# A change to a kernel

A Trainium2 kernel in raw Bass. Each change is traced through the code before it is run; then its result is given, and at the end why.

## The inputs

From the reference program:

~~~python
D_MODEL = 1024
BATCH = 1
SEQ = 512
DEPTH = 2
N_MIX_HEADS = 16
HEAD_DIM = D_MODEL // N_MIX_HEADS
N_HEADS_DIL = 6
DILATED_PAIRS = ((128, 1), (512, 4), (2048, 16))
N_HEADS_DIFF = 4
DIFF_QK_DIM = HEAD_DIM // 2
N_HEADS_SB = 6
D_MIX = (N_HEADS_DIL + N_HEADS_DIFF + N_HEADS_SB) * HEAD_DIM
IN_SIZES = (N_HEADS_DIL * HEAD_DIM,) * 3 + (N_HEADS_DIFF * 2 * DIFF_QK_DIM,) * 2 + (N_HEADS_DIFF * HEAD_DIM,) + (N_HEADS_SB * HEAD_DIM,) * 3
D_IN = sum(IN_SIZES)
D_FF = 2816
Q_BLOCK = 128
NORM_EPS = 1e-6
N_NORMS = 6
D_MIX_2 = D_MODEL
HG_WIDTH = D_MIX_2 // 2
HG_HEAD_DIM = 128
HG_HEADS = HG_WIDTH // HG_HEAD_DIM
HG_CHUNK = 64
NSA_WIDTH = D_MIX_2 - HG_WIDTH
NSA_HEAD_DIM = 64
NSA_HEADS = NSA_WIDTH // NSA_HEAD_DIM
NSA_KV_GROUPS = 2
NSA_HPG = NSA_HEADS // NSA_KV_GROUPS
CMP_BLOCK = 32
CMP_STRIDE = 16
CMP_HIDDEN = 128
SLC_BLOCK = 64
SLC_TOPK = 16
SLC_LOCAL = 2
WINDOW = 512
Q_BLOCK_2 = 64
N_BUCKETS = 32
MAX_DISTANCE = 128
ALPHA = (2.0 * DEPTH) ** 0.25
def setup_inputs(seed=0):
    out = dict(first_inputs(seed))
    for name, value in second_inputs(seed + 1).items():
        if name != "x":
            out[name + "_2"] = value
    return out
def setup_inputs(seed=0):
    import zlib
    import numpy as np
    out = dict(_drawn_inputs(seed))
    spreads = {}
    factors = {'diff_subln_gain': 3.321,
     'hg_lb_param_2': 4.544,
     'hg_norm_w_2': 8.0,
     'cmp_pos_k_2': 64.0,
     'cmp_pos_v_2': 47.011,
     'rel_bias_2': 8.0}
    for name, (base, spread) in spreads.items():
        noise = np.random.default_rng([zlib.crc32(name.encode()), seed]).standard_normal(out[name].shape)
        drawn = base * np.exp(spread * noise) if base else spread * noise
        out[name] = __import__('jax').numpy.asarray(drawn.astype(out[name].dtype))
    for name, factor in factors.items():
        out[name] = (out[name] * factor).astype(out[name].dtype)
    return out
~~~

## The kernel

This version passes the check below. Parts that the changes do not touch are left out, as marked.

~~~python
from contextlib import ExitStack
import math
import numpy as np
import concourse.bass as bass
from concourse import mybir
F32 = mybir.dt.float32
F32R = mybir.dt.float32r
BF16 = mybir.dt.bfloat16
ALU = mybir.AluOpType
ACT = mybir.ActivationFunctionType
AX_X = mybir.AxisListType.X
P = 128
S = 512
NT = S // P
# ... lines 15 to 40 left out
class Layout:
    def __init__(self, tensor, width):
        self.tensor, self.width, self.at = tensor, width, 0
    def take(self, n):
        a = self.at
        self.at += n
        assert self.at <= self.width, (self.at, self.width)
        return self.tensor[:, a:self.at]
def triangle(a):
    return [0, 512, 896, 1152][a]
def build(nc, t):
    ctx = ExitStack()
    with ctx:
        bank = [ctx.enter_context(nc.psum_tensor(f"bank{i}", [P, 512], F32)) for i in range(8)]
        base = -(-nc.sbuf_base // 64) * 64
        def at(name, floats, shape, dt=F32):
            n = int(np.prod(shape[1:])) * (2 if dt == BF16 else 4)
            assert base + 4 * floats + n <= nc.sbuf_usable_end, name
            return nc.alloc_sbuf_tensor_at(name, shape, dt, offset=base + 4 * floats)
        xT = at("xT", 0, [P, KD, S])
        yT = at("yT", 4096, [P, KD, S])
        hH = at("hH", 8192, [P, KD, S], F32R)
        hL = at("hL", 12288, [P, KD, S], F32R)
        ring = at("ring", 16384, [P, NSLOT, WIDE])
        wH = at("wH", 18432, [P, NSLOT, WIDE], F32R)
        wL = at("wL", 20480, [P, NSLOT, WIDE], F32R)
        work = at("work", 22528, [P, 3072])
        small = at("small", 25600, [P, 512])
        mats = at("mats", 26112, [P, 7, P])
        matsb = at("matsb", 27008, [P, 2, P], BF16)
        M = 27136
        guH = at("guH", M, [P, KF, S], F32R)
        guL = at("guL", M + KF * S, [P, KF, S], F32R)
        early = at("early", 8192, [P, KD, S])
        spareH = at("spareH", M + (2 * KF - 4) * S, [P, WIDE], F32R)
        spareL = at("spareL", M + (2 * KF - 2) * S, [P, WIDE], F32R)
        gfull = at("gfull", M + 2 * KF * S, [P, 2, S])
        MW = ((nc.sbuf_usable_end - base) // 4 - M - S) // 16 * 16
        spH = at("spH", M + 16 * S, [P, 2, 1280], F32R)
        spL = at("spL", M + 16 * S + 2560, [P, 2, 1280], F32R)
        negR = at("negR", M + MW - 2 * P, [P, 2, P], F32R)
        acc = at("acc", M + MW, [P, S])[:, :]
        mix = at("mix", M, [P, MW])
        projT = mix[:, 0:16 * S].rearrange("p (c s) -> p c s", c=16)
        nsem = {}
        def sem(name):
            nsem[name] = ctx.enter_context(nc.semaphore(name))
            return nsem[name]
        slot_in = [sem(f"slot_in{i}") for i in range(NSLOT)]
        w_hi = sem("w_hi")
        w_lo = sem("w_lo")
        slots_done = sem("slots_done")
        xsq_ready = sem("xsq_ready")
        xsq_summed = sem("xsq_summed")
        acc_steps = sem("acc_steps")
        stat_ready = sem("stat_ready")
        g_scaled = sem("g_scaled")
        h_hi = sem("h_hi")
        gsteps = sem("gsteps")
        o_hi = sem("o_hi")
        tab_in = sem("tab_in")
        g_free = sem("g_free")
        span_in = sem("span_in")
        silu_ready = sem("silu_ready")
        sq_ready = sem("sq_ready")
        sq_used = sem("sq_used")
        ln_ready = sem("ln_ready")
        rs_ready = sem("rs_ready")
        t_ready = sem("t_ready")
        x_ready = sem("x_ready")
        h_ready = sem("h_ready")
        par_in = sem("par_in")
        par_ready = sem("par_ready")
        seq = sem("seq")
        io = sem("io")
        x_in = [sem(f"x_in{i}") for i in range(4)]
        bias_out = ctx.enter_context(nc.semaphore("bias_out"))
        r_steps = sem("r_steps")
        tp_free = sem("tp_free")
        vp_free = sem("vp_free")
        s_ready = sem("s_ready")
        p_max = sem("p_max")
        p_exp = sem("p_exp")
        p_rec = sem("p_rec")
        p_norm = sem("p_norm")
        p_second = sem("p_second")
        p_turn = sem("p_turn")
        p_back = sem("p_back")
        o_ready = sem("o_ready")
        o_taken = sem("o_taken")
        z_ready = sem("z_ready")
        z_abs = sem("z_abs")
        z_exp = sem("z_exp")
        z_ln = sem("z_ln")
        z_sp = sem("z_sp")
        z_cum = sem("z_cum")
        z_parts = sem("z_parts")
        z_w = sem("z_w")
        z_pv = sem("z_pv")
        d_sq = sem("d_sq")
        d_sum = sem("d_sum")
        d_rs = sem("d_rs")
        d_out = sem("d_out")
        y_done = sem("y_done")
        tile_done = sem("tile_done")
        early_out = sem("early_out")
        c_ready = sem("c_ready")
        w_in1 = sem("w_in1")
        win = sem("win")
        c_hid = sem("c_hid")
        c_act = sem("c_act")
        c_out = sem("c_out")
        c_done = sem("c_done")
        c_norm = sem("c_norm")
        c_zero = sem("c_zero")
        c_half = sem("c_half")
        c_turn = sem("c_turn")
        c_back = sem("c_back")
        f_act = sem("f_act")
        f_dve = sem("f_dve")
        k_turn = sem("k_turn")
        k_back = sem("k_back")
# ... lines 163 to 168 stand in the diff
        k_dec = sem("k_dec")
        a_ready = sem("a_ready")
        a_mask = sem("a_mask")
        u_ready = sem("u_ready")
        st_ready = sem("st_ready")
        ho_ready = sem("ho_ready")
        hsq = sem("hsq")
        hsum = sem("hsum")
        hrs = sem("hrs")
        hout = sem("hout")
        hmix = sem("hmix")
        silu_g = sem("silu_g")
        gate_ready = sem("gate_ready")
        sc = Layout(work, 3072)
        sq = sc.take(2 * S).rearrange("p (b s) -> p b s", b=2)
        lnv = sc.take(S)
        rs = sc.take(S)
        tmp = sc.take(2 * S).rearrange("p (b s) -> p b s", b=2)
        gnext = small[:, 344:352]
        rlog = small[:, 340:344]
        rcol = small[:, 336:340]
        NEG1, MEAN, HEAD_MEAN, NEG_FROM, IDENT, AFTER, MASK = range(7)
        onesD, blk64, negL, ident, negones = (mats[:, i, :] for i in (MEAN, HEAD_MEAN, NEG_FROM, IDENT, NEG1))
        def slot_sem(eng, n, i=0, per=0):
            eng.wait_ge(slot_in[n % NSLOT], i * (16 * per // NSLOT) + 16 * (n // NSLOT + 1))
        def landed(eng, n, i=0, per=0):
            eng.wait_ge(w_lo, i * per + (n + 1))
        spares = set()
        def parts_of(n, per=0):
            if per == 0 and n in spares:
                return spareH[:, :], spareL[:, :]
            return wH[:, n % NSLOT, :], wL[:, n % NSLOT, :]
        def product(eng, out, n, c0, c1, hi, lo, first, last, per=0):
            a, b = (v[:, c0:c1] for v in parts_of(n, per))
            eng.matmul(out, a, hi, start=first, stop=False)
            eng.matmul(out, a, lo, start=False, stop=False)
            return eng.matmul(out, b, hi, start=False, stop=last)
        def load(eng, n, src, width, i=0, per=0):
            if per or n >= NSLOT:
                eng.wait_ge(w_lo, i * per + (n - NSLOT + 1))
            eng.dma_start(ring[:, n % NSLOT, 0:width], src).then_inc(slot_in[n % NSLOT], 16)
        def stream(eng, layer, arr, first, count, n0, width):
            def src(k):
                return arr[bass.ds(layer, 1), bass.ds(k, 1), :, 0:width].rearrange("a b p n -> (a b p) n")
            loops = count // NSLOT
            if loops:
                with eng.Fori(0, loops) as i:
                    for k in range(NSLOT):
                        load(eng, n0 + k, src(i * NSLOT + (first + k)), width, i, NSLOT)
            for k in range(loops * NSLOT, count):
                load(eng, n0 + k, src(first + k), width)
        def stream_down(eng, layer, arr, first, n0):
            with eng.Fori(0, KD // 2) as i:
                for k in range(6):
                    w = DOWN[k % 3] * P
                    load(eng, n0 + k, arr[bass.ds(layer, 1), bass.ds(i * 6 + (first + k), 1), :, 0:w]
                         .rearrange("a b p n -> (a b p) n"), w, i, 6)
        def hi(eng, n, width=WIDE, i=0, per=0):
            if n >= total_slots[0]:
                return
            slot_sem(eng, n, i, per)
            if per or (n >= NSLOT and n not in spares):
                eng.wait_ge(slots_done, i * per + (n - NSLOT + 1))
            eng.activation(parts_of(n, per)[0][:, 0:width], ring[:, n % NSLOT, 0:width], ACT.Copy).then_inc(w_hi, 1)
        def lo(eng, n, width=WIDE, i=0, per=0):
            if n >= total_slots[0]:
                return
            eng.wait_ge(w_hi, i * per + (n + 1))
            h, l = parts_of(n, per)
            eng.tensor_tensor(l[:, 0:width], ring[:, n % NSLOT, 0:width], h[:, 0:width],
                              ALU.subtract).then_inc(w_lo, 1)
        total_slots = [3]
        widths = []
        def width(n):
            return widths[n] if n < len(widths) else WIDE
        def los(eng, a, b):
            for n in range(a, b):
                lo(eng, n, width(n))
        def add_squares(eng, r, m, i=0, per=0):
# ... lines 248 to 266 left out
        def pe_stat_in(eng, p, columns=False):
# ... lines 268 to 273 left out
        def act_root(eng, q, eps, on=6):
# ... lines 275 to 293 left out
        def rest(eng, h0, m, gains):
            eng.wait_ge(h_hi, h0 + m + 1)
            if gains is None:
                eng.tensor_tensor(hL[:, m, :], xT[:, m, :], hH[:, m, :], ALU.subtract).then_inc(h_ready, 1)
            else:
                eng.scalar_tensor_tensor(hL[:, m, :], xT[:, m, :], gains[:, m:m + 1], hH[:, m, :],
                                         ALU.mult, ALU.subtract).then_inc(h_ready, 1)
# ... lines 301 to 311 left out
        def dve_post(eng, q, n, g, h0=None, gains=None, b=None):
# ... lines 313 to 321 left out
        def pair_of(eng, n, h0, banks=(0, 2)):
# ... lines 323 to 330 left out
        def pe_ffn(eng, c, n0, h0, free, stat=None):
# ... lines 332 to 380 left out
        def act_y(eng, r, n1, per_tile, m, i=0, per=0):
# ... lines 382 to 384 left out
        def dve_y(eng, r, m, i=0, per=0):
# ... lines 386 to 394 left out
        def act_silu(eng, c, n0, stat=None):
# ... lines 396 to 450 left out
        def dve_ffn(eng, c, n0, scaled):
            steps = 3 if scaled else 2
            with eng.Fori(0, KF // 2) as i:
                for k in range(2):
# ... lines 455 to 471 left out
                    eng.tensor_tensor(at_l, full, at_h, ALU.subtract).then_inc(g_free, 1)
# ... lines 473 to 477 left out
        def pe_proj_T(eng, n0, a, z, banks, h0=None, stat=None):
# ... lines 479 to 502 left out
        def pe_late(eng, half):
            s, part = divmod(half, 2)
# ... lines 505 to 522 left out
        def pe_proj_N(eng, n0, banks, w=512, per=(2, 2, 2, 2), taken=None):
# ... lines 524 to 539 left out
        def dve_proj_N(eng, n0, banks, dst, w=512, slots=4, scale=None):
# ... lines 541 to 548 left out
        sc = Layout(mix, MW)
# ... lines 550 to 580 left out
        def pe_soft(eng):
# ... lines 582 to 626 left out
            for u in range(len(units) + LAG + 1):
# ... lines 628 to 637 left out
                for half in late_halves(u):
                    pe_late(eng, half)
            mean_square(1)
            z_pair(eng, 0, (1, 3, 2))
        def dve_soft(eng):
# ... lines 643 to 662 left out
            def take(pair):
                b = bank[HEADS_OUT][:, :]
                if pair < DIL // 2:
                    eng.wait_ge(o_hi, pair + 1)
                    eng.tensor_tensor(OUT_L[pair], b, OUT_H[pair], ALU.subtract).then_inc(o_taken, 1)
# ... lines 668 to 736 left out
        def pool_diff(eng):
            for n in range(2):
# ... lines 739 to 742 left out
                eng.tensor_tensor(OUT_L[m], dfull[:, n, :], OUT_H[m], ALU.subtract).then_inc(d_out, 1)
# ... lines 744 to 748 left out
        def z_pair(eng, pair, parts=(0, 1, 3, 2)):
# ... lines 750 to 799 left out
        def dve_stick(eng):
            def take(pair):
                eng.wait_ge(o_hi, DIL // 2 + pair + 1)
                eng.tensor_tensor(OUT_L[5 + pair], bank[7][:, :], OUT_H[5 + pair],
                                  ALU.subtract).then_inc(o_taken, 1)
# ... lines 805 to 808 left out
            for h in range(SB):
# ... lines 810 to 814 left out
                for n, b in enumerate(Z_ORDER):
# ... lines 816 to 821 left out
                    eng.tensor_tensor(low, sp, high, ALU.subtract).then_inc(z_parts, 1)
# ... lines 823 to 870 left out
        def pe_tile(eng, out, n0, per, m, made, parts_h, parts_l, qs=None):
# ... lines 872 to 886 left out
        def pe_early1(eng, m, qs=None):
# ... lines 888 to 1029 left out
        with nc.Fori(0, DEPTH) as layer:
            with nc.Block() as block:
# ... lines 1032 to 1075 left out
                    act_soft(act)
                    act_stick(act)
                    act_out1(act)
                    act_root(act, 3, EPS_RMS)
                    act_split(act, 8, gcol[:, 32:40], True)
                    act_ffn(act, 1, 2, n_ffn1, 4)
                    act_split(act, 16, gnext, True)
                    hi(act, n_next + 2)
                @block.vector
                def _(dve):
                    sum_x_squares(dve, 0)
                    dve.wait_ge(par_in, 64)
                    dve.tensor_scalar(ghalf, gcol, 0.5, None, ALU.mult).then_inc(seq, 1)
                    dve.tensor_tensor(lamprod, lam_in[:, 0:64].rearrange("p (a n) -> p a n", a=2),
                                      lam_in[:, 64:128].rearrange("p (a n) -> p a n", a=2), ALU.mult).then_inc(seq, 1)
                    dve.wait_ge(seq, 2)
                    dve.tensor_reduce(lamtmp[:, 0:2], lamprod, AX_X, ALU.add).then_inc(seq, 1)
                    dve.tensor_scalar(subg, subg, small[:, 99:100], None, ALU.mult).then_inc(seq, 1)
                    dve.wait_ge(seq, 4)
                    dve.wait_ge(rs_ready, 1)
                    dve.wait_ge(bias_out, 16)
                    dve_ffn(dve, 0, n_ffn0, True)
                    dve_ys(dve, 0)
                    dve_post(dve, 1, 0, ghalf[:, 8:16], 8, gcol[:, 16:24])
                    sum_x_squares(dve, 1)
                    dve.wait_ge(rs_ready, 3)
                    for j in range(T_FIRST):
                        dve_proj_T(dve, j)
                    dve.wait_ge(r_steps, 2)
                    dve_proj_N(dve, n_in + T_FIRST, V_BANKS[0], V1[:, :, 0:512], scale=rcol)
                    dve_proj_N(dve, n_in + T_FIRST + 4, V_BANKS[1], V1[:, :, 512:1024], scale=rcol)
                    dve.wait_ge(par_ready, 1)
                    dve.tensor_tensor(lamtmp[:, 4:5], lamtmp[:, 3:4], lamtmp[:, 2:3], ALU.subtract).then_inc(seq, 1)
                    dve.wait_ge(seq, 5)
                    dve.tensor_scalar(negcol, lamtmp[:, 4:5], lam_in[:, 128:129], None, ALU.subtract).then_inc(seq, 1)
                    dve.wait_ge(seq, 6)
                    dve.wait_ge(tab_in, 16)
                    dve_soft(dve)
                    dve_stick(dve)
                    dve_out1(dve)
                    dve_post(dve, 3, 8, gcol[:, 24:32], 16, gcol[:, 32:40])
                    sum_x_squares(dve, 2)
                    dve.wait_ge(rs_ready, 5)
                    dve_ffn(dve, 1, n_ffn1, True)
                    dve_ys(dve, 2)
                    dve_post(dve, 5, 16, ghalf[:, 40:48], 24, gnext)
                @block.gpsimd
                def _(pool):
                    pool_ffn(pool, n_ffn0)
                    los(pool, n_in + 2, n_out + 2)
                    pool_diff(pool)
                    los(pool, n_out + 2, n_ffn1 + 2)
                    pool_ffn(pool, n_ffn1)
                    lo(pool, n_next + 2)
            with nc.Block() as block:
                start_layer(block)
        HQ, HGT, NQ, KCM, VCM, KSL, KWI = 0, 4, 8, 12, 13, 14, 15
        yflat = yT[:, :, :].rearrange("p c s -> p (c s)")
        sc = Layout(mix, MW)
        sc.take(16 * S)
        forget_at = sc.at
        LF = sc.take(2048).rearrange("p (b n) -> p b n", b=NT)
        HV = sc.take(2048).rearrange("p (b n) -> p b n", b=NT)
        tab2 = mix[:, forget_at:forget_at + NSA * S].rearrange("p (h s) -> p h s", h=NSA)
        span_at = sc.at
        span = sc.take(1024)
        levels = sc.take(1024).bitcast(mybir.dt.int32)
        par = sc.take(64 + 128 + 1)
        posk, posv, w2k, w2v = par[:, 0:32], par[:, 32:64], par[:, 64:128], par[:, 128:192]
        gwcol = par[:, 192:193]
        g1, b1, g2, b2 = (small[:, 8 * n:8 * n + 8] for n in range(4))
        flags = sc.take(4)
        vg = sc.take(NT * VG).rearrange("p (b n) -> p b n", b=NT)
        gate = sc.take(NT * 24).rearrange("p (b n) -> p b n", b=NT)
        chid = sc.take(128).rearrange("p (k n) -> p k n", k=2)
        kcmp = sc.take(32)
        vcmp = sc.take(128)
        valid = sc.take(1)
        both_at = sc.at
        winK = sc.take(32 * NCMP).rearrange("p (i n) -> p i n", i=16)
        winV = sc.take(32 * NCMP).rearrange("p (i n) -> p i n", i=16)
        w1k = yflat[:, 0:2048].rearrange("p (i n) -> p i n", i=16)
        w1v = yflat[:, 2048:4096].rearrange("p (i n) -> p i n", i=16)
        sc.at = both_at
        kN = sc.take(2048).rearrange("p (b n) -> p b n", b=NT)
        kT = sc.take(2048).rearrange("p (h s) -> p h s", h=HG)
# ... lines 1162 to 1167 stand in the diff
        T1 = mix[:, t_at:t_at + 2048].rearrange("p (b n) -> p b n", b=NT)
        T2 = mix[:, t_at + 2048:t_at + 4096].rearrange("p (b n) -> p b n", b=NT)
        logA, logB = kT[:, 0, :], kT[:, 1, :]
        lbp0, lbp1 = T2[:, 2, :], T2[:, 3, :]
        E = yflat[:, 0:2048].rearrange("p (r n) -> p r n", r=2)
        QI = yflat[:, 3584:4096].rearrange("p (r s) -> p r s", r=4)
        KDE = yflat[:, 2048:3584].rearrange("p (b n) -> p b n", b=3)
        def wide(v):
            return v.unsqueeze(1).broadcast_to([P, NT, 512])
        def step(ins, count):
            ins.then_inc(count, 1)
        def dve_forget(eng):
            eng.wait_ge(slots_done, n_in2 + 3)
            step(eng.tensor_tensor(T1[:, 0, :], lbp1, lbp0, ALU.subtract), f_dve)
            dve_windows(eng, 1)
            eng.wait_ge(f_act, 3)
            step(eng.scalar_tensor_tensor(T1[:, 1, :], T1[:, 0, :], 0.0, T1[:, 1, :], ALU.max, ALU.add), f_dve)
            eng.wait_ge(f_dve, 2)
            step(eng.tensor_scalar(logB, T1[:, 1, :], flags[:, 1:2], None, ALU.mult), f_dve)
            step(eng.tensor_tensor(T1[:, 2, :], T1[:, 0, :], T1[:, 1, :], ALU.subtract), f_dve)
            eng.wait_ge(f_dve, 4)
            step(eng.tensor_scalar(logA, T1[:, 2, :], flags[:, 0:1], flags[:, 2:3], ALU.mult, ALU.add), f_dve)
            eng.wait_ge(f_dve, 5)
        def dve_forget_gates(eng):
            eng.wait_ge(f_act, 6)
            step(eng.scalar_tensor_tensor(T2, LF, 0.0, T1, ALU.min, ALU.subtract), f_dve)
            eng.wait_ge(f_dve, 6)
            step(eng.tensor_tensor(T2, T2, wide(logB), ALU.add), f_dve)
            eng.wait_ge(f_dve, 7)
            eng.wait_ge(c_hid, 1)
            step(eng.tensor_tensor(kN, T2, LF, ALU.subtract), f_dve)
            step(eng.tensor_tensor(T1, wide(logA), T2, ALU.subtract), f_dve)
            eng.wait_ge(f_dve, 9)
            step(eng.tensor_tensor(LF, wide(logA), T2, ALU.max), f_dve)
        def dve_forget_last(eng):
            eng.wait_ge(f_act, 10)
            eng.wait_ge(f_dve, 10)
            step(eng.tensor_tensor(LF, LF, T1, ALU.add), f_dve)
        def act_forget(eng, n):
            if n in (1, 2, 4, 5, 9):
                eng.wait_ge(f_act, n)
            if n == 0:
                eng.wait_ge(f_dve, 1)
                step(eng.activation(T1[:, 1, :], T1[:, 0, :], ACT.Abs), f_act)
            elif n == 1:
                step(eng.activation(T1[:, 1, :], T1[:, 1, :], ACT.Exp, scale=-1.0), f_act)
            elif n == 2:
                step(eng.activation(T1[:, 1, :], T1[:, 1, :], ACT.Ln, bias=1.0), f_act)
            elif n == 3:
                eng.wait_ge(f_dve, 5)
                eng.wait_ge(vp_free, 4)
                step(eng.activation(T1, LF, ACT.Abs), f_act)
            elif n == 4:
                step(eng.activation(T1, T1, ACT.Exp, scale=-1.0), f_act)
            elif n == 5:
                step(eng.activation(T1, T1, ACT.Ln, bias=1.0), f_act)
            elif n == 6:
                eng.wait_ge(f_dve, 9)
                step(eng.activation(T1, T1, ACT.Abs), f_act)
            elif n == 7:
                step(eng.activation(kN, kN, ACT.Exp), f_act)
            elif n == 8:
                eng.wait_ge(f_act, 7)
                step(eng.activation(T1, T1, ACT.Exp, scale=-1.0), f_act)
            elif n == 9:
                step(eng.activation(T1, T1, ACT.Ln, bias=1.0), f_act)
        def dve_windows(eng, kind):
            if kind == 0:
                eng.wait_ge(tp_free, 2)
            for dst, j, pos_ in ((winK, KCM, posk), (winV, VCM, posv))[kind:kind + 1]:
                for g in range(2):
                    lo = g * DH
                    src = projT[lo:lo + DH, j, :].rearrange("p (n i) -> p i n", i=16)
                    for odd in range(2):
                        out = dst[odd * DH:(odd + 1) * DH, :, g * NCMP:(g + 1) * NCMP]
                        for half in range(2):
                            at_pos = pos_[lo:lo + DH, 16 * half + odd:16 * half + odd + 15:2]
                            eng.tensor_tensor(out[:, 8 * half:8 * half + 8, :],
                                              src[:, odd:odd + 15:2, half:half + NCMP],
# ... lines 1247 to 1251 left out
            eng.wait_ge(tp_free, 3)
            for kind, (w1, src) in enumerate(((w1k, winK), (w1v, winV))):
                for i in range(16):
                    mm = eng.matmul(bank[0][:, kind * 64:kind * 64 + 2 * NCMP], w1[:, i, :], src[:, i, :],
                                    start=(i == 0), stop=(i == 15), skip_group_check=True)
            mm.then_inc(c_hid, 1)
        def pe_compress_out(eng):
            eng.wait_ge(c_act, 1)
            for g in range(2):
                eng.matmul(bank[6][g * DH:(g + 1) * DH, 0:NCMP], w2k, chid[:, 0, g * NCMP:(g + 1) * NCMP],
                           start=True, stop=True, skip_group_check=True)
            for r in range(4):
                g = r % 2
                mm = eng.matmul(bank[7][32 * r:32 * r + NCMP, 0:DH], chid[:, 1, g * NCMP:(g + 1) * NCMP], w2v,
                                start=True, stop=True, skip_group_check=True)
            mm.then_inc(c_out, 1)
        def act_compress(eng):
            eng.wait_ge(c_hid, 1)
            eng.activation(chid[:, :, 0:2 * NCMP],
                           bank[0][:, 0:128].rearrange("p (k n) -> p k n", k=2)[:, :, 0:2 * NCMP],
                           ACT.Gelu_apprx_tanh).then_inc(c_act, 1)
        def dve_compress(eng):
            eng.wait_ge(c_out, 1)
            eng.tensor_copy(kcmp[:, 0:NCMP], bank[6][:, 0:NCMP]).then_inc(c_done, 1)
            for r in range(4):
                rows_g = slice(32 * r, 32 * r + NCMP)
                eng.tensor_copy(vcmp[rows_g, 0:DH], bank[7][rows_g, 0:DH]).then_inc(c_done, 1)
        T2_ORDER = (KCM, VCM, HQ, HQ + 1, HQ + 2, HQ + 3, HGT, HGT + 1, HGT + 2, HGT + 3,
                    KSL, KWI, NQ, NQ + 1, NQ + 2, NQ + 3)
        T2_SLOT = (0, 1, 2, 7, 8, 9, 10, 11, 12, 13, 22, 23, 24, 25, 26, 27)
        T2_EARLY = 10
        K_BANKS, SUF_BANKS = (1, 3, 4, 5), (6, 7, 0)
        def turn_bank(j):
            return 6 if j >= T2_EARLY else 7 if j == 2 else T_BANKS[j % 2]
        def act_turn(eng, j):
            eng.wait_ge(slots_done, n_in2 + T2_SLOT[j] + 1)
            p = T2_ORDER[j]
            eng.activation(projT[:, p, :], bank[turn_bank(j)][:, :], ACT.Copy,
                           scale=-DH ** -0.5 if NQ <= p < NQ + 4 else 1.0).then_inc(tp_free, 1)
        def pe_turn(eng, j, kcs=range(KD)):
            n = n_in2 + T2_SLOT[j]
            if 0 in kcs:
                if j > 2:
                    eng.wait_ge(tp_free, j if j >= T2_EARLY else j - 1)
                landed(eng, n)
            for kc in kcs:
                mm = product(eng, bank[turn_bank(j)][:, :], n, kc * P, (kc + 1) * P,
                             hH[:, kc, :], hL[:, kc, :], kc == 0, kc == KD - 1)
            if KD - 1 in kcs:
                mm.then_inc(slots_done, 1)
        def pe_hgrn_turn(eng):
            eng.wait_ge(f_act, 8)
            for h in range(HG):
                for b in range(NT):
                    mm = eng.transpose(bank[K_BANKS[h]][:, b * P:(b + 1) * P], kN[:, b, h * P:(h + 1) * P], ident)
                mm.then_inc(k_turn, 1)
        def pe_hgrn_suffix(eng):
            eng.wait_ge(f_dve, 11)
            eng.wait_ge(c_done, 5)
            eng.wait_ge(tp_free, 9)
            eng.wait_ge(span_in, 16)
            for b in range(3):
                eng.matmul(bank[SUF_BANKS[b]][:, :], mats[:, AFTER, :], LF[:, b, :],
                           start=True, stop=True).then_inc(suf_ready, 1)
        def act_hgrn_turn(eng):
            for h in range(HG):
                eng.wait_ge(k_turn, h + 1)
                if h == 0:
                    eng.wait_ge(f_dve, 10)
                eng.activation(kT[:, h, :], bank[K_BANKS[h]][:, :], ACT.Copy).then_inc(k_back, 1)
        def act_hgrn_suffix(eng):
            for b in range(3):
                eng.wait_ge(suf_ready, b + 1)
                eng.activation(KDE[:, b, :], bank[SUF_BANKS[b]][:, :], ACT.Exp).then_inc(suf_exp, 1)
        def dve_hgrn_keys(eng):
            for b in range(3):
# ... lines 1328 to 1333 stand in the diff
            eng.wait_ge(vp_free, 8)
            def decays(u):
# ... lines 1336 to 1344 stand in the diff
                eng.wait_ge(q_dec, 2 * u + 2)
                eng.wait_ge(k_dec, u + 1)
                if u:
                    eng.wait_ge(a_mask, 8 * u)
                for l in range(LEVELS):
                    eng.matmul(bank[2 + l // 4][:, (l % 4) * P:(l % 4 + 1) * P], KL[:, u % 2, l, :],
                               QR[:, u % 2, l, :], start=True, stop=True, skip_group_check=True)
                eng.matmul(bank[3][:, 3 * P:4 * P], kT[:, h, b * P:(b + 1) * P],
                           projT[:, HQ + h, b * P:(b + 1) * P], start=True, stop=True,
                           skip_group_check=True).then_inc(a_ready, 1)
            def mean_square(h):
                eng.wait_ge(hsq, h + 1)
                eng.wait_ge(st_ready, min(3 * h + 6, 12))
                if h == HG - 1:
                    eng.wait_ge(hrs, 2 * h - 1)
                eng.matmul(bank[7][:, :], onesD, sq[:, h % 2, :], start=True, stop=True).then_inc(hsum, 1)
            def update(u):
                h, b = divmod(u, NT)
                if b == NT - 1:
                    return
                if b == 0 and h >= 2:
                    eng.wait_ge(hrs, 2 * h - 3)
                n = 3 * h + b
                if n:
                    eng.wait_ge(st_ready, n)
                eng.matmul(bank[7][:, 0:P], KDE[:, b, h * P:(h + 1) * P], HV[:, b, h * P:(h + 1) * P],
                           start=True, stop=True).then_inc(u_ready, 1)
            def output(u):
                h, b = divmod(u, NT)
                eng.wait_ge(a_mask, 8 * u + 8)
                if b == 0 and h >= 2:
                    eng.wait_ge(hout, h - 1)
                o = bank[4 + h % 2][:, b * P:(b + 1) * P]
                mm = eng.matmul(o, HV[:, b, h * P:(h + 1) * P], scs[:, u % 2, :], start=True,
                                stop=(b == 0), skip_group_check=True)
                if b:
                    n = 3 * h + b - 1
                    eng.wait_ge(st_ready, n + 1)
                    mm = eng.matmul(o, ST[:, n % 4, :], QI[:, u % 4, :], start=False, stop=True,
                                    skip_group_check=True)
                mm.then_inc(ho_ready, 1)
            decays(0)
            for u in range(HU + 2):
                if u < HU:
                    if u + 1 < HU:
                        decays(u + 1)
                    scores(u)
                    if u >= 7 and u % NT == NT - 1:
                        mean_square(u // NT - 1)
                    update(u)
                if 1 <= u <= HU:
                    output(u - 1)
                if u < 2 * LATE2:
                    pe_turn(eng, T2_EARLY + u // 2, range(4 * (u % 2), 4 * (u % 2) + 4))
            mean_square(HG - 1)
        LATE2 = 16 - T2_EARLY
        def late2_done(u):
            return u // 2 - 1 if u % 2 == 0 and 1 <= u // 2 <= LATE2 else None
        def act_hgrn(eng):
            for u in range(HU + 4):
                if u < HU:
                    eng.wait_ge(dec_ready, u + 1)
                    if u >= 2:
                        eng.wait_ge(q_dec, 2 * u - 2)
                        eng.wait_ge(k_dec, u - 1)
                        eng.wait_ge(st_ready, (u - 1) // NT * 3 + min((u - 1) % NT, 3))
                    for half in range(2):
                        eng.activation(E[:, u % 2, half * 512:half * 512 + 512], bank[half][:, :],
                                       ACT.Exp).then_inc(dec_exp, 1)
                if u >= 2 and (u - 2) % NT == NT - 1 and u - 2 < HU:
                    h = (u - 2) // NT
                    eng.wait_ge(ho_ready, 4 * (h + 1))
                    eng.activation(sq[:, h % 2, :], bank[4 + h % 2][:, :], ACT.Square).then_inc(hsq, 1)
                if late2_done(u) is not None:
                    act_turn(eng, T2_EARLY + late2_done(u))
# ... lines 1420 to 1429 left out
        def dve_hgrn(eng):
            eng.wait_ge(k_back, 4)
# ... lines 1432 to 1457 left out
            for u in range(HU + 1):
                if u >= 8 and u % NT == 0:
                    head_out(u // NT - 2)
                if u < HU:
# ... lines 1462 to 1467 left out
                    for l in range(8):
                        at = (l % 4) * P
                        of, mine, into = (bank[2 + l // 4][:, at:at + P], levels[:, l * P:(l + 1) * P], scs[:, u % 2, :])
# ... lines 1471 to 1489 left out
        def pool_hgrn(eng):
            def gated(h, part):
# ... lines 1492 to 1499 left out
                else:
                    eng.wait_ge(hmix, 3 * h + 2)
                    eng.tensor_tensor(guH[:, HGT + h, :], full, guH[:, HQ + h, :], ALU.subtract).then_inc(hmix, 1)
            eng.wait_ge(k_back, 4)
# ... lines 1504 to 1512 left out
        sc.at = both_at
# ... lines 1514 to 1529 left out
        def cmp_slot(u, g):
            hp, i = divmod(u, NT)
            at = 64 * (i % 2) + 32 * g
            return pslot_c[:, hp % 2, i // 2, at:at + cw(i)]
# ... lines 1534 to 1611 left out
        def dve_nsa(eng):
# ... lines 1613 to 1615 left out
            def post(u):
# ... lines 1617 to 1625 left out
                at = 64 * (i % 2)
                both = pslot_c[:, hp % 2, i // 2, at:at + 64].rearrange("p (g n) -> p g n", g=2)[:, :, 0:cw(i)]
# ... lines 1628 to 1639 left out
            def take(hp):
                eng.wait_ge(o_hi, hp + 1)
                eng.tensor_tensor(hL[:, HG + hp, :], bank[7][:, :], hH[:, HG + hp, :], ALU.subtract).then_inc(o_taken, 1)
# ... lines 1643 to 1695 left out
        def dve_sum(eng, q, n1, per_tile, m, i=0, per=0):
# ... lines 1697 to 1702 left out
        def add_output(eng, q, m, i=0, per=0):
# ... lines 1704 to 1717 left out
        def dve_ln(eng, q, g, b, h0):
            eng.wait_ge(stat_ready, q + 1)
            for m in range(KD):
                eng.tensor_tensor(yT[:, m, :], yT[:, m, :], bank[6][:, :], ALU.subtract).then_inc(c_ready, 1)
# ... lines 1722 to 1736 left out
        with nc.Fori(0, DEPTH) as layer:
            with nc.Block() as block:
                @block.sync
                def _(sp):
# ... lines 1741 to 1750 left out
                    sp.dma_start(mix[:, span_at:span_at + 2048], t["table2"]).then_inc(span_in, 16)
# ... lines 1752 to 1762 left out
                @block.tensor
                def _(pe):
                    pe_turn(pe, 2)
                    pe_proj_N(pe, n_in2 + 3, (1, 3, 4, 5))
                    pe_compress(pe)
                    pe_turn(pe, 3)
                    pe_compress_out(pe)
                    for j in range(4, T2_EARLY - 1):
                        pe_turn(pe, j)
                    pe.wait_ge(vp_free, 4)
                    pe_hgrn_turn(pe)
                    pe_turn(pe, T2_EARLY - 1)
                    pe_hgrn_suffix(pe)
                    pe.wait_ge(k_back, HG)
                    pe_proj_N(pe, n_in2 + 14, (1, 3, 4, 5))
                    pe.wait_ge(tp_free, T2_EARLY)
                    pe.wait_ge(suf_exp, 3)
                    pe_proj_N(pe, n_vg, (6, 7, 0, 2), VG, VG_ROWS)
                    pe.wait_ge(vp_free, 12)
                    pe_hgrn(pe)
                    pe_nsa(pe)
                    pe_out(pe, n_out2, ln_free(0), [(hmix, 12), None, None, None]
                           + [(o_taken, 1 + pair) for pair in range(4)],
                           [guH[:, HQ + h, :] for h in range(HG)] + [hH[:, kc, :] for kc in range(HG, KD)],
                           [guH[:, HGT + h, :] for h in range(HG)] + [hL[:, kc, :] for kc in range(HG, KD)])
                    pe_layer_norm(pe, 0)
                    pe_ffn(pe, 0, n_ffn2, 8, ln_free(1))
                    pe_layer_norm(pe, 1)
                    pair_of(pe, n_next2, 16)
                @block.scalar
                def _(act):
                    for j in range(3):
                        act_turn(act, j)
                        if j:
                            hi(act, n_in2 + j + 2)
                    act.preload_act_table_set(EXP_LN)
                    for n in range(3):
                        act_forget(act, n)
                    act_hi(act, n_in2 + 5, 4)
                    for n in range(3, 6):
                        act_forget(act, n)
                    act_compress(act)
                    act.preload_act_table_set(EXP_LN)
                    for j in range(3, T2_EARLY):
                        act_turn(act, j)
                        hi(act, n_in2 + T2_SLOT[j] + 2)
                        if 5 <= j <= 8:
                            act_forget(act, j + 1)
                        if j == T2_EARLY - 2:
                            act_hgrn_turn(act)
                    act_hgrn_suffix(act)
                    act.wait_ge(tp_free, T2_EARLY)
                    for h in range(HG):
                        act.activation(projT[:, HGT + h, :], projT[:, HGT + h, :], ACT.Silu).then_inc(silu_g, 1)
                    act.preload_act_table_set(EXP_LN)
                    act_hi(act, n_in2 + 16, 8)
                    act.wait_ge(vp_free, 12)
                    act.activation(gate, vg[:, :, 256:280], ACT.Exp, scale=-1.0).then_inc(gate_ready, 1)
                    act_hgrn(act)
                    act_nsa(act)
                    for m in range(KD):
                        hi(act, n_out2 + m + 2)
                    act_ln(act, 0)
                    act_split(act, 0, None, False)
                    act_silu(act, 0, n_ffn2)
                    act_down(act, n_ffn2 + A, lambda m, i, per: None)
                    act_ln(act, 1)
                    act_split(act, 8, None, False)
                    hi(act, n_next2 + 2)
                @block.vector
                def _(dve):
                    dve.wait_ge(par_in, 80)
                    dve_windows(dve, 0)
                    dve_forget(dve)
                    dve_proj_N(dve, n_in2 + 3, (1, 3, 4, 5), LF)
                    dve_forget_gates(dve)
# ... lines 1839 to 1844 stand in the diff
                    dve.wait_ge(span_in, 16)
                    dve_hgrn(dve)
                    dve_nsa(dve)
                    for m in range(KD):
                        dve_sum(dve, 0, n_out2, 1, m)
                        add_output(dve, 0, m)
                    dve_ln(dve, 0, g1, b1, 8)
                    dve_ffn(dve, 0, n_ffn2, False)
                    dve_sum(dve, 1, n_ffn2 + A, 3, 0)
                    add_output(dve, 1, 0)
                    with dve.Fori(0, 3) as i:
                        for m in (1, 2):
                            dve_sum(dve, 1, n_ffn2 + A, 3, m, i, 2)
                            add_output(dve, 1, m, i, 2)
                    dve_sum(dve, 1, n_ffn2 + A, 3, KD - 1)
                    add_output(dve, 1, KD - 1)
                    dve_ln(dve, 1, g2, b2, 16)
                @block.gpsimd
                def _(pool):
                    los(pool, 3, n_in2 + 24)
                    pool_hgrn(pool)
                    los(pool, n_out2 + 2, n_ffn2 + 2)
                    pool_ffn(pool, n_ffn2)
                    lo(pool, n_next2 + 2)
            with nc.Block() as block:
                start_layer(block)
        with nc.Block() as block:
            @block.sync
            def _(sp):
                sp.dma_start(t["out"], xT[:, :, :]).then_inc(io, 16)
                sp.wait_ge(io, 16)
def alibi(n):
    return 2.0 ** (-8.0 * np.arange(1, n + 1, dtype=np.float32) / np.float32(n))
def constants():
    p = np.arange(P)[:, None]
    c = np.arange(S)[None, :]
    dist = p + (S - P) - c
    count = (dist <= 128).astype(np.int64) + (dist % 4 == 0) + (dist % 16 == 0)
    mult = np.where((dist >= 0) & (count > 0), count, 1)
    dil = [np.where((dist >= 0) & (count > 0), sl * dist - np.log(mult), BIG) for sl in alibi(DIL)]
    dif = [np.where(dist >= 0, sl * dist, BIG) for sl in alibi(DIFF)]
    table1 = np.stack(dil + dif, 1).reshape(P, -1).astype(np.float32)
    j, k = np.arange(P)[:, None], np.arange(P)[None, :]
    mats = np.zeros((7, P, P), np.float32)
    mats[0] = -1.0
    mats[1] = 1.0 / D
    mats[2] = (j // DH == k // DH) / DH
    mats[3] = -1.0 * (j >= k)
    mats[4] = np.eye(P)
    mats[5] = j > k
    mats[6] = np.where(j >= k, -BIG, 0.0)
    return table1, np.ascontiguousarray(mats.transpose(1, 0, 2))
def columns(w):
    k, n = w.shape
    return w.reshape(k // P, P, n // P, P).transpose(2, 1, 0, 3).reshape(n // P, P, k)
def rows(w, width, per):
    k, n = w.shape
    return w.reshape(k // P // per, per, P, width).transpose(0, 2, 1, 3).reshape(-1, P, per * width)
def parts(v, counts, w):
    out = np.zeros((len(counts), P, WIDE), v.dtype)
    k = 0
    for i, c in enumerate(counts):
        out[i, :, 0:c * w] = v[k:k + c].transpose(1, 0, 2).reshape(P, c * w)
        k += c
    return out
def down(w):
    return np.concatenate([parts(w[:, m * P:(m + 1) * P].reshape(KF, P, P), DOWN, P) for m in range(KD)])
def split_out(w, k):
    c = columns(w).reshape(KD, P, KD, P).transpose(0, 2, 1, 3)
    return np.concatenate([v.reshape(-1, 8, P, P).transpose(0, 2, 1, 3).reshape(-1, P, WIDE)
                           for v in (c[:, :k], c[:, k:])])
def gate_up(g, u):
    return np.stack([columns(g), columns(u)], 1).reshape(2 * KF, P, WIDE)
def by_partition(v):
    return v.reshape(-1, KD, P).transpose(2, 0, 1).reshape(P, -1)
def laid_out(x, norm_gains, w_ffn_gate, w_ffn_up, w_ffn_down, w_in, w_out, diff_lambda, diff_subln_gain, **second):
# ... lines 1921 to 1955 left out
def constants_2():
# ... lines 1957 to 1963 left out
    span, mask = np.zeros((P, 8, P), np.float32), np.zeros((P, 8, P), np.float32)
    for l in range(LEVELS):
        half = (P // 2) >> l
        mid = u // (2 * half) * (2 * half) + half
        right = u >= mid
        span[:, l] = np.where(right, (s >= mid) & (s <= u), (s > u) & (s < mid))
        mask[:, l] = right & (s // (2 * half) == u // (2 * half)) & (s < mid)
    span[:, 7] = s <= u
    mask[:, 7] = s == u
    return onehot, np.concatenate([span.reshape(P, -1), mask.reshape(P, -1)], 1)
# ... lines 1974 to 2019 left out
~~~

## The check

Each version is built for the chip and then run in the instruction-level simulator with its race detector on. The run must end, and the outputs must be finite and agree with the reference within bounds. A version can fail by a data race, a semaphore race, a deadlock, NaN or inf, wrong values, a read of memory that it has not written, or a refusal by the build. The simulator fills memory that was never written with NaN and refuses most reads of bytes that still belong to an earlier tile. The race detector takes semaphore waits and drains, with what follows from them, as order. Queue order serves between TensorE's matmuls and transposes, except in the row-tile case below; on another engine it does not order a compute instruction's write after an earlier compute instruction's read, whatever the distance. It also counts as data races, when nothing orders them, two engines on one PSUM bank and 32-partition quadrant, reads included; two matmuls from different row tiles of one tiling mode into one bank and quadrant; and two Pool instructions in which different Q7 cores both read or both write the same 16 partitions, the cores being counted from each operand's start partition. A wait on an engine's compute instruction covers its earlier compute instructions. Most reads of SBUF or PSUM bytes last written under another tensor's name are refused, padding included.

## Change 1, to the kernel above

~~~diff
--- before.py
+++ after.py
@@ -163,6 +163,7 @@
         suf_ready = sem("suf_ready")
         suf_exp = sem("suf_exp")
         kd_ready = sem("kd_ready")
+        lf_parts = sem("lf_parts")
         dec_ready = sem("dec_ready")
         dec_exp = sem("dec_exp")
         q_dec = sem("q_dec")
@@ -1162,6 +1163,7 @@
         t_at = sc.at
         QR = sc.take(2 * LEVELS * P).rearrange("p (r l s) -> p r l s", r=2, l=LEVELS)
         KL = sc.take(1792).rearrange("p (r l s) -> p r l s", r=2, l=LEVELS)
+        spanR = at("spanR", M + sc.at, [P, 1024], F32R)
         sc.take(1024)
         scs = sc.take(256).rearrange("p (r s) -> p r s", r=2)
         ST = sc.take(512).rearrange("p (r s) -> p r s", r=4)
@@ -1328,6 +1330,19 @@
                 eng.wait_ge(suf_exp, b + 1)
                 eng.tensor_tensor(KDE[:, b, :], KDE[:, b, :], kN[:, b, :], ALU.mult).then_inc(kd_ready, 1)
         HU = HG * NT
+        LFh = at("LFh", M + both_at, [P, NT, 512], F32R)
+        LFl = at("LFl", M + forget_at, [P, NT, 512], F32R)
+        def dve_decay_parts(eng):
+            eng.wait_ge(suf_ready, 3)
+            eng.wait_ge(kd_ready, 3)
+            eng.wait_ge(k_back, 4)
+            for b in range(NT):
+                eng.tensor_copy(LFh[:, b, :], LF[:, b, :]).then_inc(lf_parts, 1)
+            for b in range(NT):
+                eng.wait_ge(lf_parts, b + 1)
+                eng.tensor_tensor(LFl[:, b, :], LF[:, b, :], LFh[:, b, :], ALU.subtract).then_inc(lf_parts, 1)
+            eng.wait_ge(span_in, 16)
+            eng.tensor_copy(spanR, span).then_inc(lf_parts, 1)
         def pe_hgrn(eng):
             eng.wait_ge(suf_exp, 3)
             eng.wait_ge(kd_ready, 3)
@@ -1336,9 +1351,12 @@
                 h, b = divmod(u, NT)
                 if u:
                     eng.wait_ge(dec_exp, 2 * u)
+                else:
+                    eng.wait_ge(lf_parts, 2 * NT + 1)
                 for half in range(2):
-                    mm = eng.matmul(bank[half][:, :], LF[:, b, h * P:(h + 1) * P],
-                                    span[:, half * 512:half * 512 + 512], start=True, stop=True)
+                    over = spanR[:, half * 512:half * 512 + 512]
+                    eng.matmul(bank[half][:, :], LFh[:, b, h * P:(h + 1) * P], over, start=True, stop=False)
+                    mm = eng.matmul(bank[half][:, :], LFl[:, b, h * P:(h + 1) * P], over, start=False, stop=True)
                 mm.then_inc(dec_ready, 1)
             def scores(u):
                 h, b = divmod(u, NT)
@@ -1839,6 +1857,7 @@
                     dve_compress(dve)
                     dve_forget_last(dve)
                     dve_hgrn_keys(dve)
+                    dve_decay_parts(dve)
                     dve_proj_N(dve, n_in2 + 14, (1, 3, 4, 5), HV)
                     dve_proj_N(dve, n_vg, (6, 7, 0, 2), vg, VG, len(VG_ROWS))
                     dve_gates(dve)
~~~

### Trace

1. The hunks, in order.
 - Semaphore `lf_parts`, made by `sem(...)`, so entered in `nsem`.
 - `spanR`, F32R `[P, 1024]`, laid over the previously unnamed `sc.take(1024)` after `KL`.
 - `LFh`, F32R `[P, 4, 512]` at `both_at` (the bytes of `kN`); `LFl`, the same shape at `forget_at` (the bytes of `LF`); and `dve_decay_parts`.
 - `decays`: waits on `lf_parts`, then two F32R matmuls per half into banks 0 and 1 in place of one F32 matmul.
 - A call of `dve_decay_parts` after `dve_hgrn_keys` and before the HV projection on VectorE.

2. Places. `forget_at` is 16*512 = 8192. LF is 8192 to 10240, HV ends at 12288, `span` is 12288 to 13312 and `levels` ends at 14336. The tiles up to `both_at` depend on `VG`, which is left out. With b = `both_at`: `kN` is b to b+2048, `kT` to b+4096, and `t_at` = b+4096. `QR` takes 2*7*128 = 1792 and `KL` takes 1792, so `spanR` is `t_at`+3584 to `t_at`+4608. `T2` ends at `t_at`+4096, so the first 512 floats of `spanR` are exactly `T2[:, 3, :]`. The kept `sc.take(1024)` reserves its bytes, so `scs` and `ST` do not move. No space is added.

3. Does `LFl` destroy `LF` while a reader remains? PE reads it in `pe_hgrn_suffix`, blocks 0 to 2, each ending in `.then_inc(suf_ready, 1)`; `eng.wait_ge(suf_ready, 3)` covers all three. ACT's read, `act_forget` n=3, is f_act 4, and the chain f_act 6, f_dve 6 and onward follows it. VectorE's own last write is `LF, LF, T1, ALU.add`, f_dve 11. PE waited for 11 before the suffix, so suf_ready 3 carries that completion back to VectorE. Block 3 was not read by the suffix but was written by the same f_dve 11 instruction. The copies therefore read finished data.

4. Inside the function, VectorE queue order does not order a write after a read. Copy b reads `LF[b]` and writes `LFh[b]`; subtract b waits `lf_parts` >= b+1. Trips: b=0 waits 1, b=1 waits 2, b=3 waits 4. The four copies precede all subtracts on one FIFO engine, so value b+1 is reached by copy b's increment; subtract increments are 5 to 8. Each wait thus covers both the copy's read of `LF[b]` and its write of `LFh[b]`. Subtract b reads `LF[b]` and writes the identical addresses through `LFl[b]`, an exact in-place operation with no shifted overlap. It touches no other block. Both SBUF inputs start in partition 0, hence one quadrant.

5. Names: `LF` is last written as `mix` when copy and subtract read it. `LFl` is read by PE under `LFl`, `LFh` under `LFh`, `spanR` under `spanR`. The decays, the only printed reader of LF past this point, are the changed lines. The body of `dve_hgrn` is partly left out.

6. Does `LFh` destroy `kN` too soon? Readers: the 16 transposes of `pe_hgrn_turn`, with k_turn per head. ACT waits `k_turn` h+1 before the copy that raises `k_back`, so `k_back` 4 covers all transposes. `dve_hgrn_keys` reads `kN[b]` for b=0 to 2 and raises `kd_ready`; the wait for 3 covers them. ACT's write of `kN` is f_act 8, awaited by PE before the transposes. Windows winK and winV were consumed before c_hid 1, which is awaited before `kN` is first written. This closes.

7. `spanR` over `T2[:, 3, :]`: the last T2 readers are f_dve 8, 9 and 10, and `dve_forget_last` waits f_dve 10 before issuing f_dve 11; suf_ready 3 follows that. `T1` ends at `t_at`+2048, below `spanR`. Source `span` arrives by DMA, and `span_in` 16 is awaited directly before the copy.

8. Who writes these bytes after PE begins reading? `QR` and `KL` end where `spanR` starts; `scs` starts where it ends. `E`, `QI` and `KDE` lie in yT. `tab2` covers LF and HV; its DMA lines are left out, but its bytes were read by the old decays up to the same point. The NSA tiles restart at `both_at` and are left out. ACT, PE and VectorE enter NSA only after their hgrn loops, and ACT's last exp waits `dec_ready` 16, the end of all decay matmuls. A writer of NSA padding earlier than that would be in lines not printed, so nothing is concluded from it.

9. Deadlock: before the new block VectorE has already passed suf_exp 3 inside `dve_hgrn_keys`, which implies suf_ready 3. `k_back` 4 comes from `act_hgrn_turn` at j=8, ahead of `act_hgrn_suffix`. `span_in` 16 is already needed by the suffix. None of these depends on the HV projection. PE waits lf_parts 9 only in decays(0), after the HV and vg projections, while VectorE raised it before draining them. The count is 4 + 4 + 1 = 9 = 2*NT+1. There is no cycle.

10. First, middle and last decays. u=0 waits 9. u=7 waits dec_exp 14, so both halves of unit 6 are out of banks 0 and 1 before overwriting. u=15 waits dec_exp 30. Per half, the first matmul has start=True and the second start=False into the same whole bank, with no other group opened between them. The PSUM page of the Trainium skill says the first clears the bits and overwrites, and the next adds. `dec_ready` is on the last of four matmuls, and TensorE completes matmuls in order, so one increment covers both banks. At u=0 banks 0 and 1 were freed by the vp_free waits 8 and 12, as before.

11. Operand legality: both sides are F32R, stationary 128 by 128, moving 128 by 512, output 512 fp32 in one bank. F32 minus F32R into F32R is the form already used by `lo` and `rest`. The new start addresses come from `both_at`, possibly not a multiple of 16 floats; the SBUF page of the Trainium skill requires only element alignment, which whole-float offsets meet. `eng.tensor_copy(spanR, span)` passes the tensor itself, where the other compute operands are sliced views. Whether the builder takes it is not shown; it is a remaining risk and not a finding.

12. Values: `span` is 0 or 1, exact in F32R. LFh + LFl holds LF to the precision of two F32R parts, the scheme `product` uses. Only two products are needed because the span has no low part.

13. Layers: `lf_parts` is in `nsem` with its neighbours; the clearing code in `start_layer` is left out. The FFN later overwrites M up to 22*1024 floats under guH and guL, so stale `LFh`/`LFl` names do not reach the next layer there.

14. Forecast: no fault follows from the printed lines. The riskiest access is `LFl` written over `LF`, closed by `eng.wait_ge(suf_ready, 3)` and `eng.wait_ge(lf_parts, b + 1)`. Remaining doubt lies in the unprinted NSA tiles over `LFh` and the unsliced `spanR`. The version should pass.

Verdict before the run: it passes the check (chance of passing: 77 in 100).

### Result

The version was refused by the build.

~~~text
AssertionError: SBUF tensor spanR_5326 offset=219928 not aligned to 32
  line 2035, in kernel: build(nc, t)
  line 1166, in build: spanR = at("spanR", M + sc.at, [P, 1024], F32R)
  line 59, in at: return nc.alloc_sbuf_tensor_at(name, shape, dt, offset=base + 4 * floats)
~~~

## Trying a fix

The message refuses `spanR` because byte offset 219928 leaves 24 on division by 32. `base` is a multiple of 64 and `M` is 27136, a multiple of 8, so `sc.at` leaves 6 floats modulo 8. `QR`, `KL`, `kN` and `kT` take multiples of 8, so `both_at` leaves 6 too, after odd takes such as `par` with 193. Step 11 asked only for element alignment. The new `at("spanR", ...)` set the refusal off; `LFh` at `M + both_at` has the same slip, `LFl` at 8192 has not. Rounding `both_at` cures both and keeps `LFh` exactly over `kN`. A draft with that rounding alone built past both tensors and met a TypeError at `eng.tensor_copy(spanR, span)`: an `SBTensorHandle` where an AP is expected, step 11's remaining risk. A slice of `spanR` supplies the AP.

~~~diff
--- before.py
+++ after.py
@@ -1153,4 +1153,5 @@
         vcmp = sc.take(128)
         valid = sc.take(1)
+        sc.take(-sc.at % 8)
         both_at = sc.at
         winK = sc.take(32 * NCMP).rearrange("p (i n) -> p i n", i=16)
@@ -1343,5 +1344,5 @@
                 eng.tensor_tensor(LFl[:, b, :], LF[:, b, :], LFh[:, b, :], ALU.subtract).then_inc(lf_parts, 1)
             eng.wait_ge(span_in, 16)
-            eng.tensor_copy(spanR, span).then_inc(lf_parts, 1)
+            eng.tensor_copy(spanR[:, :], span).then_inc(lf_parts, 1)
         def pe_hgrn(eng):
             eng.wait_ge(suf_exp, 3)
~~~

Two floats of padding move `spanR` to 219936, which is 32 times 6873, and `LFh` follows. Tiles placed from `both_at` move together, so their overlaps stay as traced; the discarded draft also built past every `take`, so the space holds. The slice gives the copy an AP, and `span` already is one. The remaining risk is a race or a stale name among the unprinted NSA tiles, which no build error would have shown. Passing is likely. Chance of passing: 80 in 100.

The patched version passed the check.

The run confirms the rounded `both_at` and the sliced `spanR[:, :]` together; the patched version was not run on a chip. It cures the fault for the check and gives up only two floats of `mix`: no overlap, no part of the change. Rounding after the first `sc.at = both_at`, with `LFh` moved along, would leave the NSA start alone; that is untested.

## Why change 1 failed

The deciding rule comes from the allocator: a tensor placed at a fixed SBUF offset must start at a multiple of 32 bytes, here 8 floats, since `base` and `M` are already such multiples. The tiles that `sc.take` returns there are views of `mix`, so their own starts were never passed to the allocator.

The second hunk meets another rule of the builder, which the try reports: `eng.tensor_copy` takes an AP, and a bare tensor handle is none. `spanR[:, :]` supplies one.

On a chip. The build refuses this version, so no program exists and nothing reaches a chip.

The trace in hindsight. Step 11 went wrong. It noticed that the addresses come from `both_at`, "possibly not a multiple of 16 floats", then closed the matter with "the SBUF page of the Trainium skill requires only element alignment". That rule concerns where an instruction's operand starts; it does not speak for `alloc_sbuf_tensor_at`, which places a new named tensor. The page and the message do not conflict: they govern different things.

Step 2 left the takes before `both_at` unsummed because `VG` is not printed, yet it could be settled that the start is no multiple of 8 floats. `par`, `flags` and `valid` take 193 + 4 + 1 floats, which leaves 6 modulo 8; the other printed takes add nothing; and `NT * VG`, four times an integer, cannot bring 6 to a multiple of 8. The printed `-(-nc.sbuf_base // 64) * 64` and the `// 16 * 16` in `MW` hinted that placed tensors need rounded starts.

Step 11 was right to name the unsliced `spanR` as a risk. The ordering work in steps 3 to 10 was first exercised by the patched version, and its run reported no race and no deadlock. The doubt over the unprinted NSA tiles also brought no fault in that run.

To carry over. When a change turns part of a packed layout into a tensor placed at a fixed offset, reduce that offset modulo the allocator's alignment (32 bytes here), counting every take before it whose size is not a multiple of that alignment. Element alignment of an operand does not settle this. Pass an instruction a slice of the new tensor, not its bare handle.
